# A change to a kernel

A Trainium2 kernel in raw Bass. Each change is traced through the code before it is run; then its result is given, and at the end why.

## The inputs

From the reference program:

~~~python
D_MODEL = 1024
BATCH = 1
SEQ = 128
DEPTH = 2
DEC_BATCH = 1
DEC_SEQ = 512
PAST_LEN = 128
GRID_W = 64
ROPE_BASE = 10000.0
EPS = 1e-6
Q_BLOCK = 128
DA_HEADS = 4
DA_DH = 64
DA_OUT = DA_HEADS * 2 * DA_DH
MLA_HEADS = 8
MLA_Q_RANK = 256
MLA_KV_RANK = 128
MLA_NOPE = 64
MLA_ROPE = 32
MLA_V = 64
MLA_OUT = MLA_HEADS * MLA_V
SWA_HEADS = 8
SWA_KV_HEADS = 2
SWA_DH = 64
WINDOW = 128
W_BLOCK = 128
SWA_OUT = SWA_HEADS * SWA_DH
IN_SIZES = (DA_OUT, DA_OUT, DA_OUT, MLA_Q_RANK, MLA_KV_RANK, MLA_ROPE,
            SWA_HEADS * SWA_DH, SWA_KV_HEADS * SWA_DH, SWA_KV_HEADS * SWA_DH)
IN_COLS = 3 * DA_OUT + MLA_Q_RANK + MLA_KV_RANK + MLA_ROPE + SWA_HEADS * SWA_DH + 2 * SWA_KV_HEADS * SWA_DH
N_EXPERTS = 16
EXPERT_FF = 1024
CAPACITY_FACTOR = 2
kernel_name = 'hybrid_flow_prefix_diffmla_swa_ec'
~~~

The reference program's inputs, by name, type and shape:

~~~text
x_prompt: float32 [1, 128, 1024]
x_sample: float32 [1, 512, 1024]
cache_da_k: float32 [1, 2, 128, 4, 128]
cache_da_v: float32 [1, 2, 128, 4, 128]
cache_mla_ckv: float32 [1, 2, 128, 128]
cache_mla_krope: float32 [1, 2, 128, 32]
cache_swa_k: float32 [1, 2, 128, 2, 64]
cache_swa_v: float32 [1, 2, 128, 2, 64]
c: float32 [1, 1024]
c_ctx: float32 [1024]
w_ada: float32 [2, 1024, 6144]
b_ada: float32 [2, 6144]
norm1: float32 [2, 1024]
norm2: float32 [2, 1024]
w_in: float32 [2, 1024, 2720]
da_lq1: float32 [2, 64]
da_lk1: float32 [2, 64]
da_lq2: float32 [2, 64]
da_lk2: float32 [2, 64]
da_subln: float32 [2, 128]
mla_q_norm: float32 [2, 256]
mla_w_qb: float32 [2, 256, 768]
mla_kv_norm: float32 [2, 128]
mla_w_kvb: float32 [2, 128, 1024]
swa_sink: float32 [2, 8]
w_gate: float32 [2, 1024, 3072]
w_br_da: float32 [2, 512, 1024]
w_br_mla: float32 [2, 512, 1024]
w_br_swa: float32 [2, 512, 1024]
w_o: float32 [2, 1024, 1024]
w_router: float32 [2, 1024, 16]
w_ff1: float32 [2, 16, 1024, 1024]
w_ff3: float32 [2, 16, 1024, 1024]
w_ff2: float32 [2, 16, 1024, 1024]
final_norm: float32 [1024]
~~~

## The kernel

This version passes the check below. Parts that the changes do not touch are left out, as marked.

~~~python
import math
from contextlib import ExitStack
import numpy as np
import concourse.bass as bass
from concourse import mybir
FP32 = mybir.dt.float32
FP32R = mybir.dt.float32r
ALU = mybir.AluOpType
ACT = mybir.ActivationFunctionType
AX = mybir.AxisListType
P = 128
D = 1024
KT = D // P
DEPTH = 2
NLAT, NPR, NCTX = 512, 128, 128
T = NLAT + NPR
TT = T // P
PRT = TT - 1
LT = NLAT // P
KEYS = NLAT + NCTX + NPR
# ... lines 21 to 24 left out
DA_H, DH = 4, 64
# ... lines 26 to 29 left out
IN_COLS = 3 * BR + QR + KVR + MROPE + SW_H * DH + 2 * SW_KV * DH
MLA_AT = 3 * BR
SWQ_AT = MLA_AT + QR + KVR + MROPE
SWK_AT = SWQ_AT + SW_H * DH
SWV_AT = SWK_AT + SW_KV * DH
NE, FF = 16, 1024
CAP_L, CAP_P = 2 * NLAT // NE, 2 * NPR // NE
CAP = CAP_L + CAP_P
# ... lines 38 to 43 stand in the diff
def _layout(parts):
    at, out = 0, {}
    for name, width in parts:
        out[name] = (at, at + width)
        at += width
    return out, at
CONST, CONST_COLS = _layout([
    ("ident", P), ("swap", P), ("swap32", MROPE), ("ones", P), ("mask_before", P), ("mask_after", P),
    ("iota", CAP_L), ("cos64", NLAT), ("sin64", NLAT), ("cos32", NLAT), ("sin32", NLAT)])
ROWS, NROWS = _layout([
    ("b_ada", 48), ("norm1", KT), ("norm2", KT), ("q_norm", 2), ("kv_norm", 1), ("subln", 1),
    ("final", KT), ("c", KT), ("c_ctx", KT)])
def shape_constants():
# ... lines 57 to 85 left out
    lam = np.array([[0.8 - 0.6 * math.exp(-0.3 * l) for l in range(DEPTH)]]).T
    lam = np.concatenate([lam, 1.0 - lam], axis=1).astype(np.float32)
# ... lines 88 to 90 left out
    def block(kind, c0, width=512):
# ... lines 92 to 122 left out
def _turns(parts):
    at, out = 0, {}
    for name, n in parts:
        out[name] = at
        at += n
    return out, at
# ... lines 129 to 135 stand in the diff
    ("pairs", 0)])
MM["combine_p"] = _mm_dense + PAIRS * PAIR_MM
MM_LAYER = MM["combine_p"] + 1
# ... lines 139 to 149 stand in the diff
NORM1_AT = 7
MM["norm1"] = MM["ada"] + NORM1_AT
SW_Q = [MM["mla_in"] + n for n in (4, 6, 8, 9)]
MLA_NORM = [MM["mla_in"] + n for n in (5, 7)]
DA_K = [MM["da_k_rot"] + 2 * m + 1 for m in range(4)]
DA_ROT = [MM["da_k_rot"] + (2 * m if m < 4 else 4 + m) for m in range(8)]
SW_K, SW_V = MM["sw_kv_rot"] + 2, MM["sw_kv_rot"] + 5
SW_ROT = [MM["sw_kv_rot"] + n for n in (0, 1, 3, 4, 6)]
H_TILES, H_AT = [], {}
def _h_tiles(name, turns, chunks, cols):
    H_AT[name] = len(H_TILES)
    for t_, c_, (c0, width) in zip(turns, chunks, cols):
        H_TILES.append((t_, c_, c0, width))
_four = [(m * P, P) for m in range(4)]
_h_tiles("da_q", [MM["da_q"] + m for m in range(4)], [FIRST["in"] + 2] * 4, _four)
_h_tiles("da_k", DA_K, [FIRST["in"] + 4] * 4, _four)
# ... lines 166 to 198 left out
def t_order(n, per_tile, every):
    p, o, at = {}, {}, 0
    for s in range(n + 2):
        if 1 <= s <= n:
            p[s - 1] = at
            at += 1
        if every and s >= per_tile + 3 and (s - 3) % per_tile == 0:
            o[(s - 3) // per_tile - 1] = at
            at += 1
    for t in range(TT):
        if t not in o:
# ... lines 210 to 221 stand in the diff
}
def build(nc, a):
    ctx = ExitStack()
    with ctx:
        place = {}
# ... lines 227 to 237 left out
        ctx.enter_context(nc.sbuf_tensor("arena", [P, ARENA], FP32))
        place["end"] = 0
        def sem(name):
            return ctx.enter_context(nc.semaphore(name))
# ... lines 242 to 248 left out
        pt = sb("pt", [P, 2, T])
# ... lines 250 to 254 left out
        rstd = tmp_r = sb("rstd", [P, T])
        const = sb("const", [P, CONST_COLS])
        rows = sb("rows", [NROWS, P])
        cols = sb("cols", [P, NROWS])
# ... lines 259 to 265 left out
        lam = sb("lam", [P, 8])
        ctx_in = sb("ctx_in", [P, 352])
        new_out = sb("new_out", [P, 512])
        stat = sb("stat", [P, 64])
# ... lines 270 to 278 left out
        def view(at, *shape):
            n = int(np.prod(shape))
            assert at + n <= SCRATCH, (at, shape)
            v = scratch[:, at:at + n]
            if len(shape) == 1:
                return v
            if len(shape) == 2:
                return v.rearrange("p (a b) -> p a b", b=shape[1])
            return v.rearrange("p (a b c) -> p a b c", b=shape[1], c=shape[2])
        ident = c_("ident")
        ones = c_("ones")
        da_q, da_k = view(0, 4, T), view(2560, 4, KEYS)
# ... lines 291 to 297 stand in the diff
        ml_q = [view(5120 + i * T, T) for i in range(2)]
        ml_k = [view(6400 + i * KEYS, KEYS) for i in range(2)]
        ml_otok = view(7936, TT, 512)
        ml_p = [view(10496 + i * T, T) for i in range(2)]
        ml_o = view(2048, 4, T)
        sw_q, sw_kraw = view(12288, 4, T), view(2560, KEYS)
        sw_k = view(3328, 2, KEYS)
        sw_v = view(4864, KEY_TILES, SW_KV * DH)
        sw_o = view(5632, 2, 512)
        sw_vraw = view(6656, T)
        sw_p = [view(6656 + i * 512, 512) for i in range(2)]
# ... lines 309 to 334 left out
        mm = [ctx.enter_context(nc.psum_tensor(f"mm{i}", [P, 1024], FP32)) for i in range(2)]
        tp = ctx.enter_context(nc.psum_tensor("tp", [P, 1024], FP32))
        oo = [ctx.enter_context(nc.psum_tensor(f"oo{i}", [P, 512], FP32)) for i in range(2)]
        slot_in = [sem(f"slot{i}_in") for i in range(RING)]
        chunks_free = sem("chunks_free")
        mm_full = [sem(f"mm{i}_full") for i in range(2)]
        mm_empty = [sem(f"mm{i}_empty") for i in range(2)]
        t_full, t_empty = sem("t_full"), sem("t_empty")
        o_full = [sem(f"o{i}_full") for i in range(2)]
        o_empty = [sem(f"o{i}_empty") for i in range(2)]
        const_in, x_in = sem("const_in"), sem("x_in")
        small_in, ctx_kin, ctx_vin, sw_vin, wr_in = (sem("small_in"), sem("ctx_kin"), sem("ctx_vin"),
                                                     sem("sw_vin"), sem("wr_in"))
        small_free, layer_free = sem("small_free"), sem("layer_free")
        cols_ready, silu_e, silu_ready, mod_ready = (sem("cols_ready"), sem("silu_e"), sem("silu_ready"),
                                                     sem("mod_ready"))
        lam_e, lam_e_done = sem("lam_e"), sem("lam_e_done")
        sq_ready, sq_used, var_ready, r0_ready = sem("sq_ready"), sem("sq_used"), sem("var_ready"), sem("r0_ready")
        scaled, h_ready = sem("scaled"), sem("h_ready")
# ... lines 354 to 359 stand in the diff
        c_normed, kr_ready, mq_roped = sem("c_normed"), sem("kr_ready"), sem("mq_roped")
        sw_kready, sw_roped = sem("sw_kready"), sem("sw_roped")
        sink_in, sink_e = sem("sink_in"), sem("sink_e")
        x_ready, sum_ready = sem("x_ready"), sem("sum_ready")
        x_spilled, x_back = sem("x_spilled"), [sem(f"x_back{i}") for i in range(2)]
        h_hi_ready, h_lo_ready = sem("h_hi_ready"), sem("h_lo_ready")
        dw_hi_ready, dw_ready, dw_used = sem("dw_hi_ready"), sem("dw_ready"), sem("dw_used")
        lg_ready, lg_e, aff_ready, pos_ready = sem("lg_ready"), sem("lg_e"), sem("aff_ready"), sem("pos_ready")
        hotp_ready, hot_ready, hotw_ready = sem("hotp_ready"), sem("hot_ready"), sem("hotw_ready")
        xhi_ready, xe_ready = sem("xhi_ready"), sem("xe_ready")
        w_hi_ready, w_ready, w_used = sem("w_hi_ready"), sem("w_ready"), sem("w_used")
        silu_out, hid_ready, hid_hi_ready = sem("silu_out"), sem("hid_ready"), sem("hid_hi_ready")
        ye_stored, ye_back, ye_done = sem("ye_stored"), sem("ye_back"), sem("ye_done")
        ye_hi_ready, aff_slot_ready = sem("ye_hi_ready"), sem("aff_slot_ready")
        y_ready, y_sent = sem("y_ready"), sem("y_sent")
        pe_waited = sem("pe_waited")
# ... lines 376 to 384 left out
        def wait_mm_full(eng, l, j, e=None):
            eng.wait_ge(mm_full[j % 2], mm_count(l, j, e))
        def wait_mm_empty(eng, l, j, e=None):
            eng.wait_ge(mm_empty[j % 2], mm_count(l, j, e))
        def wait_mm_read(eng, l, j, e=None):
            eng.wait_ge(mm_empty[j % 2], mm_count(l, j, e) + 1)
        def wait_t_full(eng, l, j, e=None):
            eng.wait_ge(t_full, t_count(l, j, e))
        def wait_t_empty(eng, l, j, e=None):
            eng.wait_ge(t_empty, t_count(l, j, e))
        def wait_t_read(eng, l, j, e=None):
            eng.wait_ge(t_empty, t_count(l, j, e) + 1)
        def wait_o_full(eng, l, j, e=None):
            eng.wait_ge(o_full[j % 2], o_count(l, j, e))
        def wait_o_empty(eng, l, j, e=None):
            eng.wait_ge(o_empty[j % 2], o_count(l, j, e))
# ... lines 401 to 414 left out
        def _(sp):
            sp.dma_start(const[:, :], a["const"]).then_inc(const_in, 16)
            sp.dma_start(tok[:, 0:LT, :], a["x_sample"][0].rearrange("(t p) c -> p t c", p=P)).then_inc(x_in, 16)
            sp.dma_start(tok[:, PRT, :], a["x_prompt"][0]).then_inc(x_in, 16)
            def chunk_source(l, kind, k0, c0, width):
# ... lines 420 to 424 left out
                w = {"ada": "w_ada", "in": "w_in", "gate": "w_gate", "br_da": "w_br_da",
                     "br_mla": "w_br_mla", "br_swa": "w_br_swa", "o": "w_o"}[kind]
                return a[w][l, r0:r0 + HALF * P, c0:c0 + width].rearrange("(k p) c -> p k c", p=P)
            def chunk_target(kind, slot, width):
                if kind == "qb":
                    return ring[slot][:, :, :].rearrange("p k c -> p (k c)")[:, 0:2 * MH * MQ].rearrange(
                        "p (k c) -> p k c", k=2)
# ... lines 432 to 438 stand in the diff
                                       ("subln", "da_subln", 1)):
                    lo, hi = ROWS[name]
                    sp.dma_start(rows[lo:hi, :], a[key][l].rearrange("(r c) -> r c", c=P)).then_inc(small_in, 16)
                for name, src in (("final", a["final_norm"]), ("c", a["c"][0]), ("c_ctx", a["c_ctx"])):
                    lo, hi = ROWS[name]
                    sp.dma_start(rows[lo:hi, :], src.rearrange("(r c) -> r c", c=P)).then_inc(small_in, 16)
                for i, key in enumerate(("da_lq1", "da_lk1", "da_lq2", "da_lk2")):
                    sp.dma_start(bc[:, i * DH:(i + 1) * DH], a[key][l].partition_broadcast(P)).then_inc(small_in, 16)
                sp.dma_start(bc[:, 4 * DH:4 * DH + SW_H], a["swa_sink"][l].partition_broadcast(P)).then_inc(small_in, 16)
                sp.dma_start(bc[:, 4 * DH + SW_H:], a["lam"][l].partition_broadcast(P)).then_inc(small_in, 16)
                def load(i):
                    kind, k0, c0, width = CHUNKS[i]
                    sp.wait_ge(chunks_free, l * LAYER_CHUNKS + (i + 1))
                    if i == FIRST["in"] + 2:
                        sp.dma_start(a["x_spill"], x[:, :, :]).then_inc(x_spilled, 16)
# ... lines 454 to 457 left out
                sp.wait_ge(layer_free, l + 1)
                sp.dma_start(da_ctx, a["cache_da_k"][0, l].rearrange("t h d -> t (h d)")).then_inc(ctx_kin, 16)
                sp.dma_start(ctx_in[:, 0:KVR], a["cache_mla_ckv"][0, l]).then_inc(ctx_kin, 16)
                sp.dma_start(ctx_in[:, KVR + MNOPE:KVR + MQ], a["cache_mla_krope"][0, l]).then_inc(ctx_kin, 16)
                sp.dma_start(ctx_in[:, 224:352], a["cache_swa_k"][0, l].rearrange("t h d -> t (h d)")).then_inc(ctx_kin, 16)
                sp.dma_start(da_v[:, LT, :], a["cache_da_v"][0, l].rearrange("t h d -> t (h d)")).then_inc(ctx_vin, 16)
                sp.dma_start(wr[:, :, :], a["w_router"][l].rearrange("(k p) e -> p k e", p=P)).then_inc(wr_in, 16)
                for i in range(FIRST["in"], FIRST["qb"] + 2):
                    load(i)
                for i in range(FIRST["qb"] + 2, N_DENSE):
                    if i == N_DENSE - 1:
                        wait_mm_full(sp, l, MM["sw_out"] + 14)
                        for n, tiles in enumerate((slice(0, 2), slice(2, KT))):
                            sp.dma_start(x[:, tiles, :], a["x_spill"][:, tiles, :]).then_inc(x_back[n], 16)
                    if i == FIRST["br_swa"] - 4:
                        wait_mm_full(sp, l, MM["mla_out"] + 1)
# ... lines 474 to 476 left out
                with sp.Fori(0, PAIRS) as e:
# ... lines 478 to 480 left out
                    for half, blocks in ((0, hidden), (1, hidden), (0, out), (1, out)):
                        for w, c0 in blocks:
                            for k0 in (0, HALF):
                                sp.wait_ge(chunks_free, l * LAYER_CHUNKS + e * PAIR_CHUNKS + (i + 1))
# ... lines 485 to 488 left out
            sp.wait_ge(y_ready, 2)
            sp.dma_start(a["y_sample"][0].rearrange("(t p) c -> p t c", p=P), tok[:, 0:LT, :]).then_inc(y_sent, 16)
            sp.dma_start(a["y_prompt"][0], tok[:, PRT, :]).then_inc(y_sent, 16)
            sp.wait_ge(y_sent, 32)
            sp.wait_ge(new_sent, DEPTH * NEW_STORES * 16)
            sp.wait_ge(v_sent, DEPTH * 2 * 16)
        @block.gpsimd
        def _(pool):
            pool.sem_inc(chunks_free, RING)
            pool.sem_inc(small_free, 1)
# ... lines 499 to 505 stand in the diff
                for n in range(24):
                    pool.wait_ge(w_ready, ada_part(l, n * UNITS + UNITS - 1))
                    pool.sem_inc(chunks_free, 1)
                consumed(MM["da_v"] + TT - 1, 2)
                consumed(MM["da_q"] + 3, 2)
# ... lines 511 to 523 left out
                with pool.Fori(0, PAIRS) as e:
                    for n in range(PAIR_CHUNKS):
                        pool.wait_ge(w_ready, pair_part(l, e, n * UNITS + UNITS - 1))
                        pool.sem_inc(chunks_free, 1)
        @block.tensor
        def _(pe):
# ... lines 530 to 603 left out
            def attention(l, n, score, tiles, p_ready, probs, v_of, width, tr, t_p, o_base, after):
                for s in range(n + 2):
                    if s < n:
                        score(s)
                    if 1 <= s <= n:
# ... lines 609 to 614 left out
                        last.then_inc(t_full, 1)
                    if s >= 2:
# ... lines 617 to 623 left out
                        last.then_inc(o_full[o % 2], 1)
                    after(s)
            def turn_outputs(l, j, o_tok, ready, n):
                pe.wait_ge(ready, n)
                wait_t_empty(pe, l, j)
                for k in range(4):
                    last = pe.transpose(tp[:, k * P:(k + 1) * P], o_tok[:, k * P:(k + 1) * P], ident)
                last.then_inc(t_full, 1)
            def latent_keys(t):
                return [(0, 512, 0), (512, T, 512)] if t < LT else [(T, KEYS, 0)]
            def window(t):
                lo, hi = max(t - 1, 0), min(t + 1, LT - 1)
                return lo, hi
            def window_tiles(t):
                if t == PRT:
# ... lines 639 to 645 stand in the diff
                pe.wait_ge(silu_ready, l + 1)
                for b in range(12):
                    j = ada_turn(b)
                    wait_mm_empty(pe, l, j)
                    for c in range(ADA_JOB):
                        m = ADA_JOB * b + c
                        pe.wait_ge(w_ready, ada_part(l, m))
                        for kk in range(UK):
                            k = c * UK + kk
                            for i, (a_, b_) in enumerate(((c_hi, w_lo), (c_lo, w_hi), (c_hi, w_hi))):
                                last = pe.matmul(mm[j % 2][0:2, 0:512], a_[:, k, :], b_[m % SPLITS][:, kk, :],
                                                 start=(k == 0 and i == 0), stop=(k == KT - 1 and i == 2))
                        last.then_inc(mm_full[j % 2] if c == ADA_JOB - 1 else w_used, 1)
# ... lines 659 to 662 left out
                wait_t_empty(pe, l, TR["ada"])
                pe.sem_inc(pe_waited, 1)
                for m in range(48):
                    last = pe.transpose(tp[:, 2 * m:2 * m + 2], ada_row[0:2, m * P:(m + 1) * P], ident[0:2, 0:2])
                last.then_inc(t_full, 1)
                pe.wait_ge(ctx_kin, l * 64 + 64)
                wait_t_empty(pe, l, TR["da_ctx"])
                for m in range(4):
                    last = pe.transpose(tp[:, m * P:(m + 1) * P], da_ctx[:, m * P:(m + 1) * P], ident)
                last.then_inc(t_full, 1)
                c = FIRST["in"]
                wait_chunks(l, c, 2)
                values(l, c, MM["da_v"], 0, 512, lambda k: pe.wait_ge(h_ready, l * 2 * KT + (k + 1)))
                def da_rotate(m):
                    src = da_q[:, m, 0:NLAT] if m < 4 else da_k[:, m - 4, 0:NLAT]
                    j = DA_ROT[m]
                    wait_mm_read(pe, l, MM["da_q"] + m if m < 4 else DA_K[m - 4])
                    wait_mm_empty(pe, l, j)
                    pe.matmul(mm[j % 2][:, 0:NLAT], c_("swap"), src, start=True, stop=True).then_inc(mm_full[j % 2], 1)
                for q in range(4):
                    product_h(l, q, (lambda k: pe.wait_ge(h_lo_ready, l * KT + (k + 1))) if q == 0 else None)
                for m in range(4):
                    da_rotate(m)
                    product_h(l, H_AT["da_k"] + m)
                for m in range(4, 8):
                    da_rotate(m)
                wait_t_empty(pe, l, TR["da_new"])
                for m in range(4):
                    last = pe.transpose(tp[:, m * P:(m + 1) * P], da_k[:, m, T:KEYS], ident)
                last.then_inc(t_full, 1)
                pe.wait_ge(da_roped, l + 1)
                wait_t_read(pe, l, TR["da_ctx"])
# ... lines 695 to 732 stand in the diff
                    wait_t_read(pe, l, TR["da"] + DA_TO[PRT])
                branch_out(l, FIRST["br_da"] - 2, MM["da_out"], da_q, da_turned, H_AT["da_gate"])
                wait_t_empty(pe, l, TR["mla_ctx"])
                pe.transpose(tp[:, 0:P], ctx_in[:, 0:KVR], ident)
                pe.transpose(tp[0:MQ, P:2 * P], ctx_in[:, KVR:KVR + MQ], ident).then_inc(t_full, 1)
# ... lines 738 to 751 left out
                pe.sem_inc(pe_waited, 1)
                pe.matmul(mm[j % 2][MNOPE:MQ, 0:NLAT], c_("swap32", slice(MNOPE, MQ)), ml_k[0][MNOPE:MQ, 0:NLAT],
                          start=True, stop=True).then_inc(mm_full[j % 2], 1)
                pe.wait_ge(c_normed, l * 2 + 2)
                wait_t_read(pe, l, TR["mla_ctx"])
# ... lines 757 to 1038 left out
        def _(act):
            def copy(out, in_, scale=1.0):
                return act.activation(out, in_, ACT.Copy, scale=scale)
# ... lines 1042 to 1063 left out
            def hi_of_tile(l, q):
                _, chunk, c0, width = H_TILES[q]
# ... lines 1066 to 1075 left out
            def gates(l, turn, turned, q0):
                for m in range(KT):
# ... lines 1078 to 1083 left out
                    act.activation(tmp[m % 2][:, :], mm[j % 2][:, 0:T], ACT.Exp, scale=-1.0).then_inc(mm_empty[j % 2], 1)
                    if m == 0:
                        turned()
            def exps(l, i0, i, j, out, width, sum_at):
                act.wait_ge(nm_ready, l * NM_LAYER + (i0 + i + 1))
# ... lines 1089 to 1095 stand in the diff
                act.wait_ge(lam_e, l + 1)
                act.activation(lam[:, 2:4], lam[:, 0:2], ACT.Exp).then_inc(lam_e_done, 1)
                def hi_of_ada(b):
                    for m in range(ADA_JOB * b, ADA_JOB * (b + 1)):
                        p = m - SPLITS
# ... lines 1101 to 1111 left out
                for b in range(12):
# ... lines 1113 to 1121 left out
                    copy(ada_row[0:2, b * 512:(b + 1) * 512], mm[j % 2][0:2, 0:512]).then_inc(mm_empty[j % 2], 1)
                shifts(l, 0, 0)
                wait_t_full(act, l, TR["da_ctx"])
                copy(da_k[:, :, NLAT:T], tp[:, 0:512].rearrange("p (m t) -> p m t", m=4)).then_inc(t_empty, 1)
# ... lines 1126 to 1130 left out
                for t in range(TT):
                    j = MM["da_v"] + t
                    wait_mm_full(act, l, j)
                    copy(da_v[:, t if t < LT else PRT + 1, :], mm[j % 2][:, 0:512]).then_inc(mm_empty[j % 2], 1)
                for m in range(4):
# ... lines 1136 to 1142 stand in the diff
                        hi_of_tile(l, 4 + m + 1)
                    wait_mm_full(act, l, j)
                    copy(da_k[:, m, 0:NLAT], mm[j % 2][:, 0:NLAT])
                    copy(da_k[:, m, T:KEYS], mm[j % 2][:, NLAT:T]).then_inc(mm_empty[j % 2], 1)
                wait_mm_read(act, l, MM["da_v"] + TT - 1)
                act.dma_start(a["new_da_v"][0, l].rearrange("t h d -> t (h d)"), da_v[:, PRT + 1, :]).then_inc(v_sent, 16)
                wait_t_full(act, l, TR["da_new"])
                copy(new_out[:, :], tp[:, 0:512]).then_inc(t_empty, 1)
                wait_t_read(act, l, TR["da_new"])
                act.dma_start(a["new_da_k"][0, l].rearrange("t h d -> t (h d)"), new_out[:, :]).then_inc(new_sent, 16)
                def turn_probs(l, j, i, n):
                    wait_t_full(act, l, j)
                    copy(pt[:, i % 2, 0:n * P], tp[:, 0:n * P]).then_inc(t_empty, 1)
                def turn_out_da(t):
# ... lines 1157 to 1180 stand in the diff
                act.drain()
                act.activation(da_r0, da_r0, ACT.Exp, scale=-0.5).then_inc(rs_done, 1)
                gates(l, MM["da_out"], lambda: [turn_out_da(t) for t in range(TT)], H_AT["da_gate"])
                act.wait_ge(merged_ready, l * 3 + 1)
                act.wait_ge(v_sent, l * 32 + 16)
                wait_t_full(act, l, TR["mla_ctx"])
                copy(ckv[:, NLAT:T], tp[:, 0:P])
                copy(ml_k[0][MNOPE:MQ, NLAT:T], tp[MNOPE:MQ, P:2 * P]).then_inc(t_empty, 1)
                for m in range(2):
# ... lines 1190 to 1192 left out
                    copy(cq[:, m, :], mm[j % 2][:, 0:T]).then_inc(mm_empty[j % 2], 1)
# ... lines 1194 to 1197 left out
                copy(ckv[:, T:KEYS], mm[j % 2][:, NLAT:T]).then_inc(mm_empty[j % 2], 1)
# ... lines 1199 to 1202 left out
                copy(ml_k[0][MNOPE:MQ, T:KEYS], mm[j % 2][MNOPE:MQ, NLAT:T]).then_inc(mm_empty[j % 2], 1)
# ... lines 1204 to 1220 left out
                for t in range(KEY_TILES):
                    j = MM["mla_v"] + t
                    wait_mm_full(act, l, j)
                    copy(ml_v[:, t, :], mm[j % 2][:, 0:512]).then_inc(mm_empty[j % 2], 1)
                wait_t_full(act, l, TR["mla_new"])
                act.wait_ge(new_sent, l * NEW_STORES * 16 + 16)
                copy(new_out[:, 0:P + MROPE], tp[:, 0:P + MROPE]).then_inc(t_empty, 1)
                wait_t_read(act, l, TR["mla_new"])
                act.dma_start(a["new_mla_ckv"][0, l], new_out[:, 0:P]).then_inc(new_sent, 16)
                act.dma_start(a["new_mla_krope"][0, l], new_out[:, P:P + MROPE]).then_inc(new_sent, 16)
                def head_in(hd, piece):
                    j = mla_prep(hd, piece)
                    wait_mm_full(act, l, j)
                    if piece == 0:
                        copy(ml_q[hd % 2][0:MQ, :], mm[j % 2][0:MQ, 0:T], MQ ** -0.5).then_inc(mm_empty[j % 2], 1)
                    else:
                        copy(ml_k[hd % 2][0:MNOPE, :], mm[j % 2][0:MNOPE, 0:KEYS]).then_inc(mm_empty[j % 2], 1)
                head_in(0, 0)
                head_in(0, 1)
                for s in range(MLA_N + 2):
                    if s < MLA_N:
                        hd, t = divmod(s, TT)
                        if 1 <= t <= 2 and hd < MH - 1:
                            head_in(hd + 1, t - 1)
                        width = T if t < LT else P
# ... lines 1246 to 1252 stand in the diff
                        turn_probs(l, TR["mla"] + MLA_TP[s - 1], s - 1, 5 if (s - 1) % TT < LT else 1)
                def mla_turned():
                    for t in range(TT):
                        wait_t_full(act, l, TR["mla"] + MLA_TO[t])
                        copy(ml_o[:, :, t * P:(t + 1) * P],
                             tp[:, 0:512].rearrange("p (m t) -> p m t", m=4)).then_inc(t_empty, 1)
                wait_o_full(act, l, OO["mla"] + MLA_N - 1)
# ... lines 1260 to 1263 left out
                copy(sw_kraw[:, NLAT:T], tp[:, 0:P]).then_inc(t_empty, 1)
# ... lines 1265 to 1268 left out
                copy(sw_kraw[:, T:KEYS], mm[j % 2][:, NLAT:T]).then_inc(mm_empty[j % 2], 1)
                j = SW_V
                wait_mm_full(act, l, j)
                copy(sw_vraw, mm[j % 2][:, 0:T]).then_inc(mm_empty[j % 2], 1)
                wait_t_full(act, l, TR["sw_vt"])
                copy(sw_v[:, 0:LT, :], tp[:, 0:NLAT].rearrange("p (t c) -> p t c", c=P))
                copy(sw_v[:, PRT + 1, :], tp[:, NLAT:T]).then_inc(t_empty, 1)
                wait_t_read(act, l, TR["sw_vt"])
                act.dma_start(a["new_swa_v"][0, l].rearrange("t h d -> t (h d)"), sw_v[:, PRT + 1, :]).then_inc(v_sent, 16)
                wait_t_full(act, l, TR["sw_new"])
                act.wait_ge(new_sent, l * NEW_STORES * 16 + 48)
                copy(new_out[:, 0:P], tp[:, 0:P]).then_inc(t_empty, 1)
                wait_t_read(act, l, TR["sw_new"])
                act.dma_start(a["new_swa_k"][0, l].rearrange("t h d -> t (h d)"), new_out[:, 0:P]).then_inc(new_sent, 16)
                def win_tiles(t):
                    return 1 if t == PRT else min(t + 1, LT - 1) - max(t - 1, 0) + 2
                for s in range(SW_N + 2):
                    if s < SW_N:
                        t, hd = divmod(s, SW_H)
                        width = win_tiles(t) * P
# ... lines 1289 to 1295 stand in the diff
                            act.wait_ge(sink_in, l * TT + (t + 1))
                            act.activation(stat[:, 40:48], stat[:, 32:40], ACT.Exp).then_inc(sink_e, 1)
                    elif s % 2 == 0 and s <= SW_N:
                        turn_probs(l, TR["sw"] + SW_TP[s - 1], s - 1, win_tiles((s - 1) // SW_H))
                    for t in range(TT):
                        if s == SW_H * (t + 1) + 3:
                            wait_t_full(act, l, TR["sw"] + SW_TO[t])
                            copy(sw_q[:, :, t * P:(t + 1) * P],
                                 tp[:, 0:512].rearrange("p (m t) -> p m t", m=4)).then_inc(t_empty, 1)
                def sw_turned():
                    wait_t_full(act, l, TR["sw"] + SW_TO[PRT])
                    copy(sw_q[:, :, PRT * P:T], tp[:, 0:512].rearrange("p (m t) -> p m t", m=4)).then_inc(t_empty, 1)
                wait_o_full(act, l, OO["sw"] + SW_N - 1)
# ... lines 1309 to 1315 left out
                act.activation(aff[:, :, :], aff[:, :, :], ACT.Exp).then_inc(lg_e, 1)
                for t in range(TT):
                    wait_t_full(act, l, TR["h_tok"] + t)
                    copy(tok[:, t, :], tp[:, :]).then_inc(t_empty, 1)
# ... lines 1320 to 1423 left out
        def _(dve):
            def tt(out, in0, in1, op):
                return dve.tensor_tensor(out, in0, in1, op)
            def ts(out, in0, s1, op0, s2=None, op1=None):
                if op1 is None:
                    return dve.tensor_scalar(out, in0, s1, None, op0)
                return dve.tensor_scalar(out, in0, s1, s2, op0, op1)
            def stt(out, in0, s, in1, op0, op1):
                return dve.scalar_tensor_tensor(out=out, in0=in0, scalar=s, in1=in1, op0=op0, op1=op1)
# ... lines 1433 to 1465 left out
            def lo_of_tile(l, q):
                _, chunk, c0, width = H_TILES[q]
# ... lines 1468 to 1472 left out
            def merge(l, turn, first, q0):
                for m in range(KT):
# ... lines 1475 to 1491 left out
                    dve.sem_inc(mm_empty[j % 2], 1)
                dve.sem_inc(merged_ready, 1)
            def neg_max(l, j, width, at):
                wait_mm_full(dve, l, j)
                return dve.tensor_reduce(stat[:, at:at + 1], mm[j % 2][:, 0:width], AX.X, ALU.max, negate=True)
            def turn_probs(l, j, i, n):
                wait_t_full(dve, l, j)
                dve.tensor_copy(pt[:, i % 2, 0:n * P], tp[:, 0:n * P]).then_inc(t_empty, 1)
            for t in range(TT):
                dve.wait_ge(t_full, t + 1)
                dve.tensor_copy(x[:, :, t * P:(t + 1) * P],
                                tp[:, :].rearrange("p (k t) -> p k t", k=KT)).then_inc(t_empty, 1)
            dve.memset(ctx_in[:, :], 0.0)
# ... lines 1505 to 1511 stand in the diff
                dve.sem_inc(t_empty, 1)
                dve.sem_inc(cols_ready, 1)
                dve.wait_ge(silu_e, l + 1)
                ts(silu_t[:, :], silu_t[:, :], 1.0, ALU.add)
                dve.drain()
                dve.reciprocal(silu_t[:, :], silu_t[:, :])
                dve.drain()
                for g, name in enumerate(("c", "c_ctx")):
                    lo, hi = ROWS[name]
                    tt(silu_t[:, g * KT:(g + 1) * KT], silu_t[:, g * KT:(g + 1) * KT], cols[:, lo:hi], ALU.mult)
# ... lines 1522 to 1529 left out
                dve.tensor_reduce(lam[:, 0:2], bc[:, 0:4 * DH].rearrange("p (g d) -> p g d", g=2)[:, :, 0:DH],
                                  AX.X, ALU.add).then_inc(lam_e, 1)
# ... lines 1532 to 1547 left out
                wait_t_full(dve, l, TR["ada"])
                tt(mod[:, :, :], tp[:, 0:96].rearrange("p (m g) -> p m g", g=2),
                   cols[:, b0:b0 + 48].unsqueeze(2).to_broadcast([P, 48, 2]), ALU.add).then_inc(t_empty, 1)
# ... lines 1551 to 1560 left out
                wait_mm_full(dve, l, MM["da_v"] + TT - 1)
# ... lines 1562 to 1565 left out
                for q in range(1, 5):
                    lo_of_tile(l, q)
                for m in range(8):
                    dst = da_q[:, m, 0:NLAT] if m < 4 else da_k[:, m - 4, 0:NLAT]
                    last = rope(l, DA_ROT[m], dst, slice(0, P), c_("cos64"), c_("sin64"), tmp[m % 2])
# ... lines 1571 to 1601 stand in the diff
                dve.wait_ge(rs_done, l + 1)
                tt(da_ss, da_ss, da_r0, ALU.mult)
                dve.drain()
                tt(da_ss, da_ss, da_r0, ALU.mult)
                dve.drain()
# ... lines 1607 to 1612 stand in the diff
                    r_ = da_r0[:, t * DA_H:(t + 1) * DA_H]
                    tt(o_, o_, r_.unsqueeze(2).to_broadcast([P, DA_H, P]), ALU.mult).then_inc(o_ready, 1)
                merge(l, MM["da_out"], True, H_AT["da_gate"])
                for q in range(1, 6):
                    lo_of_tile(l, H_AT["mla_in"] + q)
                refine_rstd(l, MLA_NORM[0], 1, QR)
                for m in range(2):
                    last = stt(cq[:, m, :], cq[:, m, :], col("q_norm", m), rstd[:, :], ALU.mult, ALU.mult)
# ... lines 1621 to 1629 left out
                wait_t_read(dve, l, TR["mla_ctx"])
# ... lines 1631 to 1644 left out
                def mla_keep(i):
                    hd, t = divmod(i, TT)
                    o = OO["mla"] + i
                    s0 = 16 + i % 8
# ... lines 1649 to 1718 left out
                        turn_probs(l, TR["sw"] + SW_TP[s - 1], s - 1, win_tiles((s - 1) // SW_H))
# ... lines 1720 to 1791 left out
                lo, _ = CONST["iota"]
# ... lines 1793 to 1938 left out
def kernel(**inputs):
# ... lines 1940 to 1942 left out
    table, lam = shape_constants()
# ... lines 1944 to 1955 left out
~~~

## The check

Each version is built for the chip and then run in the instruction-level simulator with its race detector on. The run must end, and the outputs must be finite and agree with the reference within bounds. A version can fail by a data race, a semaphore race, a deadlock, NaN or inf, wrong values, a read of memory that it has not written, or a refusal by the build. The simulator fills memory that was never written with NaN and refuses most reads of bytes that still belong to an earlier tile. The race detector takes semaphore waits and drains, with what follows from them, as order. Queue order serves between TensorE's matmuls and transposes, except in the row-tile case below; on another engine it does not order a compute instruction's write after an earlier compute instruction's read, whatever the distance. It also counts as data races, when nothing orders them, two engines on one PSUM bank and 32-partition quadrant, reads included; two matmuls from different row tiles of one tiling mode into one bank and quadrant; and two Pool instructions in which different Q7 cores both read or both write the same 16 partitions, the cores being counted from each operand's start partition. A wait on an engine's compute instruction covers its earlier compute instructions. Most reads of SBUF or PSUM bytes last written under another tensor's name are refused, padding included.

## Change 1, to the kernel above

~~~diff
--- before.py
+++ after.py
@@ -38,6 +38,7 @@
 PAIRS = NE // 2
 SLOTS_P = NE * CAP_P
 NEG = -1.0e30
+BIG = 3.0e38
 RING = 6
 HALF = 4
 CHUNK = HALF * 512
@@ -129,7 +130,7 @@
 DA_N, SW_N, MLA_N = TT * DA_H, TT * SW_H, TT * MH
 PAIR_MM, PAIR_T, PAIR_O = 8, 4, 8
 MM, _mm_dense = _turns([
-    ("ada", 13), ("da_v", TT), ("da_q", 4), ("da_k_rot", 12), ("da_s", 2 * DA_N),
+    ("ada", 13), ("da_v", TT), ("da_q", 4), ("da_k_rot", 12), ("da_s", 2),
     ("da_out", 16), ("mla_in", 10), ("kr_rot", 1), ("mla_v", KEY_TILES),
     ("mla_heads", MLA_N + 3 * MH), ("mla_out", 16), ("sw_kv_rot", 7),
     ("sw_s", SW_N), ("sw_out", 16), ("o", 8), ("norm2", 1), ("router", 1), ("gather_p", 2),
@@ -139,11 +140,11 @@
 MM_USES = [(MM_LAYER + 1) // 2, MM_LAYER // 2]
 T_BEFORE = TT
 TR, _t_dense = _turns([
-    ("cols", 1), ("ada", 1), ("da_ctx", 1), ("da_new", 1), ("da", DA_N + TT), ("mla_ctx", 1), ("mla_new", 1),
+    ("cols", 1), ("ada", 1), ("da_ctx", 1), ("da_new", 1), ("da", 1 + TT), ("mla_ctx", 1), ("mla_new", 1),
     ("mla", MLA_N + TT), ("sw_ctx", 1), ("sw_vt", 1), ("sw_new", 1), ("sw", SW_N + TT), ("lg", 1), ("aff", 1), ("h_tok", TT),
     ("pos", 1), ("hot_p", 1), ("pairs", 0)])
 T_LAYER = _t_dense + PAIRS * PAIR_T
-OO, _o_dense = _turns([("da", DA_N), ("mla", MLA_N), ("sw", SW_N), ("pairs", 0)])
+OO, _o_dense = _turns([("da", 2), ("mla", MLA_N), ("sw", SW_N), ("pairs", 0)])
 O_LAYER = _o_dense + PAIRS * PAIR_O
 O_USES = [O_LAYER // 2, O_LAYER // 2]
 assert O_LAYER % 2 == 0 and _o_dense % 2 == 0
@@ -210,12 +211,12 @@
             o[t] = at
             at += 1
     return p, o
-DA_TP, DA_TO = t_order(DA_N, DA_H, False)
+DA_TO = [1 + t for t in range(TT)]
 SW_TP, SW_TO = t_order(SW_N, SW_H, True)
 MLA_TP, MLA_TO = t_order(MLA_N, MH, False)
 NEW_STORES = 4
 SMALL_LOADS = 15
-NM_LAYER = 2 * DA_N + MLA_N + SW_N
+NM_LAYER = MLA_N + SW_N
 PER_LAYER = {
     "sq_ready": 2 * KT + 3, "sq_used": 2 * (KT - 1) + 1, "var_ready": 4, "r0_ready": 4,
     "scaled": 2 * KT, "h_ready": 2 * KT,
@@ -291,7 +292,10 @@
         da_v = view(5632, KEY_TILES, 512)
         da_o = view(12288, TT, 512)
         da_ss, da_r0 = view(14848, DA_N), view(14880, DA_N)
-        da_p = [[view(9728 + (2 * i + m) * T, T) for m in range(2)] for i in range(2)]
+        da_p1 = [view(8704 + i * T, T) for i in range(3)]
+        da_p2 = [view(8704 + (3 + i) * T, T) for i in range(2)]
+        da_s1, da_nm, da_s2, da_c = view(14912, DA_N), view(14944, 2, 2), view(14952, 2), view(14960, 2)
+        da_zero = view(14968, 1)
         da_ctx = view(0, 512)
         cq, ckv = view(0, 2, T), view(1280, KEYS)
         ml_v = view(2048, KEY_TILES, 512)
@@ -354,6 +358,9 @@
         da_roped, da_kctx_sent, nm_ready, p_mixed = (sem("da_roped"), sem("da_ctx_done"), sem("nm_ready"),
                                                      sem("p_mixed"))
         new_ready, new_sent, v_sent = sem("new_ready"), sem("new_sent"), sem("v_sent")
+        da_scored, da_moved, da_exped = sem("da_scored"), sem("da_moved"), sem("da_exped")
+        da_turned_p, da_copied = sem("da_turned_p"), sem("da_copied")
+        da_valued, da_kept = sem("da_valued"), sem("da_kept")
         ss_ready, o_ready = sem("ss_ready"), sem("o_ready")
         rs_ln, rs_done = sem("rs_ln"), sem("rs_done")
         e_ready, merged_ready = sem("e_ready"), sem("merged_ready")
@@ -432,7 +439,7 @@
                 if kind == "kvb":
                     return ring[slot][:, :, :].rearrange("p k c -> p (k c)")[:, 0:MH * (MNOPE + MV)]
                 return ring[slot][:, :, 0:width]
-            with sp.Fori(0, DEPTH) as l:
+            for l in range(DEPTH):
                 sp.wait_ge(small_free, l + 1)
                 for name, key, per in (("b_ada", "b_ada", 48), ("norm1", "norm1", KT), ("norm2", "norm2", KT),
                                        ("q_norm", "mla_q_norm", 2), ("kv_norm", "mla_kv_norm", 1),
@@ -499,7 +506,7 @@
             for s in (*mm_empty, t_empty, *o_empty):
                 pool.sem_inc(s, 1)
             pool.sem_inc(ye_stored, 32)
-            with pool.Fori(0, DEPTH) as l:
+            for l in range(DEPTH):
                 def consumed(turn, n, e=None):
                     wait_mm_full(pool, l, turn, e)
                     pool.sem_inc(chunks_free, n)
@@ -639,7 +646,7 @@
                     return 1
                 lo, hi = window(t)
                 return hi - lo + 2
-            with pe.Fori(0, DEPTH) as l:
+            for l in range(DEPTH):
                 pe.wait_ge(small_in, l * SMALL_LOADS * 16 + SMALL_LOADS * 16)
                 wait_t_empty(pe, l, TR["cols"])
                 pe.transpose(tp[:, 0:NROWS], rows[:, :], ident[0:NROWS, 0:NROWS]).then_inc(t_full, 1)
@@ -695,38 +702,50 @@
                 pe.wait_ge(ctx_vin, l * 16 + 16)
                 wait_mm_read(pe, l, MM["da_v"] + TT - 1)
                 wait_mm_read(pe, l, MM["da_v"] + TT - 2)
-                def da_score(i, m):
+                for b in range(2):
+                    wait_mm_empty(pe, l, MM["da_s"] + b)
+                    wait_o_empty(pe, l, OO["da"] + b)
+                    pe.sem_inc(mm_full[b], 1)
+                    pe.sem_inc(o_full[b], 1)
+                wait_t_empty(pe, l, TR["da"])
+                pe.sem_inc(t_full, 1)
+                def da_tiles(i):
+                    return list(range(5)) if i // DA_H < LT else [PRT + 1]
+                def da_score(i):
                     t, hd = divmod(i, DA_H)
-                    j = MM["da_s"] + 2 * i + m
-                    r = slice(m * DH, (m + 1) * DH)
-                    wait_mm_empty(pe, l, j)
-                    for lo, hi, at in latent_keys(t):
-                        last = pe.matmul(mm[j % 2][:, at:at + hi - lo], da_q[r, hd, t * P:(t + 1) * P],
-                                         da_k[r, hd, lo:hi], start=True, stop=True)
-                    last.then_inc(mm_full[j % 2], 1)
-                for s in range(DA_N + 2):
-                    i = s - 2
+                    if i > 0:
+                        pe.wait_ge(da_moved, l * 2 * DA_N + 2 * i)
+                    parts = latent_keys(t)
+                    for lo, hi, at in parts:
+                        for m in range(2):
+                            r = slice(m * DH, (m + 1) * DH)
+                            last = pe.matmul(mm[m][:, at:at + hi - lo], da_q[r, hd, t * P:(t + 1) * P],
+                                             da_k[r, hd, lo:hi], start=True, stop=True)
+                            if (lo, hi, at) == parts[-1]:
+                                last.then_inc(da_scored, 1)
+                for s in range(DA_N + 3):
                     if s < DA_N:
-                        da_score(s, 0)
-                    if i >= 0:
-                        n_tiles = 5 if i // DA_H < LT else 1
+                        da_score(s)
+                    if 2 <= s < DA_N + 2:
+                        i = s - 2
                         pe.wait_ge(p_mixed, l * DA_N + (i + 1))
-                        wait_t_empty(pe, l, TR["da"] + DA_TP[i])
-                        for b in range(n_tiles):
-                            last = pe.transpose(tp[:, b * P:(b + 1) * P], da_p[i % 2][0][:, b * P:(b + 1) * P], ident)
-                        last.then_inc(t_full, 1)
-                    if s < DA_N:
-                        da_score(s, 1)
-                    if i >= 0:
+                        if i > 0:
+                            pe.wait_ge(da_copied, l * DA_N + i)
+                        for b in range(len(da_tiles(i))):
+                            last = pe.transpose(tp[:, b * P:(b + 1) * P], da_p1[i % 3][:, b * P:(b + 1) * P], ident)
+                        last.then_inc(da_turned_p, 1)
+                    if s >= 3:
+                        i = s - 3
                         t, hd = divmod(i, DA_H)
-                        o = OO["da"] + i
-                        wait_t_read(pe, l, TR["da"] + DA_TP[i])
-                        wait_o_empty(pe, l, o)
-                        for b in range(n_tiles):
-                            last = pe.matmul(oo[o % 2][:, 0:P], pt[:, i % 2, b * P:(b + 1) * P],
-                                             da_v[:, b if t < LT else PRT + 1, hd * P:(hd + 1) * P],
-                                             start=(b == 0), stop=(b == n_tiles - 1))
-                        last.then_inc(o_full[o % 2], 1)
+                        pe.wait_ge(da_copied, l * DA_N + i + 1)
+                        if i >= 2:
+                            pe.wait_ge(da_kept, l * DA_N + i - 1)
+                        tiles = da_tiles(i)
+                        for b, tile in enumerate(tiles):
+                            last = pe.matmul(oo[i % 2][:, 0:P], pt[:, i % 2, b * P:(b + 1) * P],
+                                             da_v[:, tile, hd * P:(hd + 1) * P],
+                                             start=(b == 0), stop=(b == len(tiles) - 1))
+                        last.then_inc(da_valued, 1)
                 def da_turned():
                     for t in range(TT):
                         turn_outputs(l, TR["da"] + DA_TO[t], da_o[:, t, :], o_ready, l * 3 * TT + (t + 1))
@@ -1089,7 +1108,7 @@
                 wait_mm_full(act, l, j)
                 act.activation(out, mm[j % 2][:, 0:width], ACT.Exp, bias=stat[:, sum_at:sum_at + 1],
                                accum_out=stat[:, sum_at + 16:sum_at + 17])
-            with act.Fori(0, DEPTH) as l:
+            for l in range(DEPTH):
                 act.wait_ge(cols_ready, l + 1)
                 lo, hi = ROWS["c"][0], ROWS["c_ctx"][1]
                 act.activation(silu_t[:, :], cols[:, lo:hi], ACT.Exp, scale=-1.0).then_inc(silu_e, 1)
@@ -1136,7 +1155,7 @@
                     j = MM["da_q"] + m
                     hi_of_tile(l, m + 1)
                     wait_mm_full(act, l, j)
-                    copy(da_q[:, m, :], mm[j % 2][:, 0:T], DH ** -0.5).then_inc(mm_empty[j % 2], 1)
+                    copy(da_q[:, m, :], mm[j % 2][:, 0:T], -(DH ** -0.5)).then_inc(mm_empty[j % 2], 1)
                 for m in range(4):
                     j = DA_K[m]
                     if m < 3:
@@ -1157,24 +1176,33 @@
                     wait_t_full(act, l, TR["da"] + DA_TO[t])
                     copy(da_q[:, :, t * P:(t + 1) * P], tp[:, 0:512].rearrange("p (m t) -> p m t", m=4),
                          lam[:, 7:8]).then_inc(t_empty, 1)
-                def keep_squares(i):
-                    o = OO["da"] + i
-                    wait_o_full(act, l, o)
-                    act.activation(rstd[:, 0:P], oo[o % 2][:, 0:P], ACT.Square, accum_out=da_ss[:, i:i + 1])
+                def da_exps(i):
+                    width = T if i // DA_H < LT else P
+                    for m in range(2):
+                        act.wait_ge(da_moved, l * 2 * DA_N + (2 * i + m + 1))
+                        p_ = (da_p1[i % 3] if m == 0 else da_p2[i % 2])[:, 0:width]
+                        total = da_s1[:, i:i + 1] if m == 0 else da_s2[:, i % 2:i % 2 + 1]
+                        act.activation(p_, p_, ACT.Exp, bias=da_nm[:, i % 2, m:m + 1], scale=-1.0, accum_out=total)
+                        act.drain()
+                        act.sem_inc(da_exped, 1)
+                def da_copy(i):
+                    width = T if i // DA_H < LT else P
+                    act.wait_ge(da_turned_p, l * DA_N + i + 1)
+                    if i >= 2:
+                        act.wait_ge(da_valued, l * DA_N + i - 1)
+                    copy(pt[:, i % 2, 0:width], tp[:, 0:width]).then_inc(da_copied, 1)
+                def da_squares(i):
+                    act.wait_ge(da_valued, l * DA_N + i + 1)
+                    act.activation(rstd[:, 0:P], oo[i % 2][:, 0:P], ACT.Square, accum_out=da_ss[:, i:i + 1])
                     act.drain()
                     act.sem_inc(ss_ready, 1)
-                for s in range(DA_N + 3):
+                for s in range(DA_N + 4):
+                    if s >= 4:
+                        da_squares(s - 4)
+                    if s < DA_N:
+                        da_exps(s)
                     if 2 <= s < DA_N + 2:
-                        turn_probs(l, TR["da"] + DA_TP[s - 2], s - 2, 5 if (s - 2) // DA_H < LT else 1)
-                    if s >= 3:
-                        keep_squares(s - 3)
-                    if s < DA_N:
-                        width = T if s // DA_H < LT else P
-                        for m in range(2):
-                            j = MM["da_s"] + 2 * s + m
-                            exps(l, 0, 2 * s + m, j, da_p[s % 2][m][:, 0:width], width, 2 * (s % 4) + m)
-                            act.drain()
-                            act.sem_inc(mm_empty[j % 2], 1)
+                        da_copy(s - 2)
                 hi_of_tile(l, H_AT["da_gate"])
                 act.wait_ge(rs_ln, l + 1)
                 act.activation(da_r0, da_ss, ACT.Ln)
@@ -1246,7 +1274,7 @@
                         j = mla_s(s)
                         if 1 <= s and s % 2 == 0:
                             turn_probs(l, TR["mla"] + MLA_TP[s - 1], s - 1, 5 if (s - 1) % TT < LT else 1)
-                        exps(l, 2 * DA_N, s, j, ml_p[s % 2][:, 0:width], width, s % 8)
+                        exps(l, 0, s, j, ml_p[s % 2][:, 0:width], width, s % 8)
                         act.drain()
                         act.sem_inc(mm_empty[j % 2], 1)
                     elif s % 2 == 0 and s <= MLA_N:
@@ -1289,7 +1317,7 @@
                         j = MM["sw_s"] + s
                         if 1 <= s and s % 2 == 0:
                             turn_probs(l, TR["sw"] + SW_TP[s - 1], s - 1, win_tiles((s - 1) // SW_H))
-                        exps(l, 2 * DA_N + MLA_N, s, j, sw_p[s % 2][:, 0:width], width, hd)
+                        exps(l, MLA_N, s, j, sw_p[s % 2][:, 0:width], width, hd)
                         act.drain()
                         act.sem_inc(mm_empty[j % 2], 1)
                         if hd == SW_H - 1:
@@ -1505,7 +1533,7 @@
             dve.drain()
             dve.sem_inc(x_ready, 1)
             dve.sem_inc(layer_free, 1)
-            with dve.Fori(0, DEPTH) as l:
+            for l in range(DEPTH):
                 wait_t_full(dve, l, TR["cols"])
                 dve.tensor_copy(cols[:, :], tp[:, 0:NROWS])
                 dve.drain()
@@ -1571,31 +1599,54 @@
                     if m < 3:
                         lo_of_tile(l, H_AT["da_k"] + m + 1)
                 last.then_inc(da_roped, 1)
+                dve.memset(da_zero, 0.0)
+                dve.drain()
+                def da_move(i):
+                    width = T if i // DA_H < LT else P
+                    for m in range(2):
+                        dve.wait_ge(da_scored, l * 2 * DA_N + (2 * i + m + 1))
+                        if m == 0 and i >= 3:
+                            dve.wait_ge(da_turned_p, l * DA_N + i - 2)
+                        if m == 1 and i >= 2:
+                            dve.wait_ge(p_mixed, l * DA_N + i - 1)
+                        dve.tensor_tensor_reduce((da_p1[i % 3] if m == 0 else da_p2[i % 2])[:, 0:width],
+                                                 mm[m][:, 0:width], da_zero.to_broadcast([P, width]), 1.0, BIG,
+                                                 ALU.add, ALU.min, da_nm[:, i % 2, m:m + 1]).then_inc(da_moved, 1)
                 def mix(i):
                     width = T if i // DA_H < LT else P
-                    s0 = 16 + 2 * (i % 4)
-                    for m in range(2):
-                        wait_mm_read(dve, l, MM["da_s"] + 2 * i + m)
-                    dve.reciprocal(stat[:, s0:s0 + 2], stat[:, s0:s0 + 2])
+                    dve.wait_ge(da_exped, l * 2 * DA_N + 2 * (i + 1))
+                    c = slice(i % 2, i % 2 + 1)
+                    dve.reciprocal(da_c[:, c], da_s2[:, c])
                     dve.drain()
-                    p1, p2 = da_p[i % 2][0][:, 0:width], da_p[i % 2][1][:, 0:width]
-                    ts(p2, p2, stat[:, s0 + 1:s0 + 2], ALU.mult, lam[:, 5:6], ALU.mult)
+                    stt(da_c[:, c], da_c[:, c], lam[:, 5:6], da_s1[:, i:i + 1], ALU.mult, ALU.mult)
                     dve.drain()
-                    stt(p1, p1, stat[:, s0:s0 + 1], p2, ALU.mult, ALU.add).then_inc(p_mixed, 1)
+                    p1, p2 = da_p1[i % 3][:, 0:width], da_p2[i % 2][:, 0:width]
+                    stt(p1, p2, da_c[:, c], p1, ALU.mult, ALU.add).then_inc(p_mixed, 1)
                 def da_keep(i):
                     t, hd = divmod(i, DA_H)
-                    o = OO["da"] + i
-                    dve.wait_ge(ss_ready, l * DA_N + (i + 1))
-                    dve.tensor_copy(da_o[:, t, hd * P:(hd + 1) * P], oo[o % 2][:, 0:P]).then_inc(o_empty[o % 2], 1)
-                for s in range(DA_N + 3):
+                    dve.wait_ge(ss_ready, l * DA_N + i + 1)
+                    dve.tensor_copy(da_o[:, t, hd * P:(hd + 1) * P], oo[i % 2][:, 0:P]).then_inc(da_kept, 1)
+                for s in range(DA_N + 4):
                     if s < DA_N:
-                        for m in range(2):
-                            neg_max(l, MM["da_s"] + 2 * s + m, T if s // DA_H < LT else P, 2 * (s % 4) + m)\
-                                .then_inc(nm_ready, 1)
+                        da_move(s)
+                    if s == DA_N:
+                        for b in range(2):
+                            dve.sem_inc(mm_empty[b], 1)
                     if 1 <= s <= DA_N:
                         mix(s - 1)
-                    if s >= 3:
-                        da_keep(s - 3)
+                    if s >= 4:
+                        da_keep(s - 4)
+                dve.wait_ge(da_copied, l * DA_N + DA_N)
+                dve.wait_ge(ss_ready, l * DA_N + DA_N)
+                dve.drain()
+                for b in range(2):
+                    dve.sem_inc(o_empty[b], 1)
+                dve.sem_inc(t_empty, 1)
+                dve.reciprocal(da_s1, da_s1)
+                dve.drain()
+                for _ in range(2):
+                    tt(da_ss, da_ss, da_s1, ALU.mult)
+                    dve.drain()
                 lo_of_tile(l, H_AT["da_gate"])
                 ts(da_ss, da_ss, 1.0 / P, ALU.mult, EPS, ALU.add).then_inc(rs_ln, 1)
                 dve.drain()
@@ -1607,6 +1658,8 @@
                 ts(da_ss, da_ss, -0.5, ALU.mult, 1.5, ALU.add)
                 dve.drain()
                 tt(da_r0, da_r0, da_ss, ALU.mult)
+                dve.drain()
+                tt(da_r0, da_r0, da_s1, ALU.mult)
                 dve.drain()
                 for t in range(TT):
                     o_ = da_o[:, t, :].rearrange("p (h d) -> p h d", h=DA_H)
~~~

### Trace

1. Hunks in order.
- `BIG` is added.
- `da_s` in `MM` goes from 40 turns to 2, `da` in `TR` to 1+TT, `da` in `OO` to 2.
- `DA_TO` becomes 1..5; `NM_LAYER` loses 2·DA_N.
- New scratch views: `da_p1` (3), `da_p2` (2), `da_s1`, `da_nm`, `da_s2`, `da_c`, `da_zero`.
- Seven new semaphores.
- `Fori` over layers becomes `range` on all five engines.
- PE: one-off turn waits; `da_score` writes `mm[0]` and `mm[1]`; transposes go into `tp`, value matmuls into `oo[i%2]`.
- ACT: `da_q` scale negated; `da_exps`, `da_copy`, `da_squares`; `exps` offsets for MLA and SWA.
- DVE: `da_move`, new `mix`, `da_keep`, turn releases, `da_s1` scaling of `da_ss` and `da_r0`.

2. Turn counts. DA_N = 20. `MM` drops 38 and `OO` drops 18, both even, so every `j % 2` is kept and the `O_LAYER` assert holds. `MM["da_s"]` = 13+5+4+12 = 34, so `+b` maps to buffer b. `OO["da"]` = 0. PE increments `mm_full[b]`, `o_full[b]` and `t_full` once, and DVE increments the matching empties once. NM offsets 0 and MLA_N match `NM_LAYER`. The counts balance.

3. Layout. `da_v` spans 5632 to 5632+6·512 = 8704. `da_p1` spans 8704..10624 and `da_p2` 10624..11904, below `da_o` at 12288. `da_ss` is 14848..14868, `da_r0` 14880..14900, `da_s1` 14912..14932, `da_nm` 14944..14948, `da_s2` 14952..14954, `da_c` 14960..14962, `da_zero` 14968. These views do not overlap one another. The SCRATCH constant is left out.

4. PSUM writes in `da_score`. m=0 uses rows 0:64 into `mm[0]`, m=1 rows 64:128 into `mm[1]`. The two row tiles land in different tensors. Across i, `da_moved >= 2i` waits for both DVE reads of i−1. DVE reads `mm[m]` after `da_scored >= 2i+m+1`. The increment sits on the last part of each m, and matmuls complete in order (the Trainium skill, "TensorE: Matmul & The Clock Gate"), so the first part is covered. `mm[0]` being read while m=1 writes `mm[1]` involves different banks.

5. `da_p1` and `da_p2`. For `da_move(3)`, m=0 overwrites `da_p1[0]` after `da_turned_p >= 1`, which marks the transposes of i=0; those followed `p_mixed >= 1`. For `da_move(2)`, m=1 waits `p_mixed >= 1`, the read of `da_p2[0]` in `mix(0)`. ACT's exps wait on `da_moved`; `mix` waits `da_exped >= 2(i+1)`; PE waits on `p_mixed`. The chain is complete.

6. `da_nm[:, i%2, m]` is written by `da_move(i)` and read as bias by `da_exps(i-2)`. `mix(i-2)` at DVE step i−1 waits `da_exped >= 2(i-1)` before `da_move(i)` issues, which closes it.

7. Does ACT's write of `da_s2[:, i%2]` in `da_exps(i)`, m=1, race the reciprocal in `mix(i-2)`? ACT waits `da_moved >= 2i+2`. That instruction follows the drains in `mix(i-2)`. Ordered.

8. `da_c[:, i%2]`: the reciprocal in `mix(i)` writes it, and the last `stt` of `mix(i-2)` reads it as a scalar. The two drains of `mix(i-1)` lie between them, so the write is ordered after the read.

9. `tp` and `pt`. Transposes of i wait `da_copied >= i`, the read of `tp` for i−1. `da_copy(i)` waits `da_turned_p >= i+1` and `da_valued >= i-1`, which is the matmul of i−2 reading `pt[:, i%2]`. The value matmul waits `da_copied >= i+1`. All three are ordered.

10. `oo[i%2]`. The matmul of i waits `da_kept >= i-1` (the DVE copy of i−2, which followed `ss_ready`). ACT squares after `da_valued >= i+1`, and DVE copies after `ss_ready >= i+1`, so no two engines share the bank. `rstd[:, 0:P]` writes have a drain between them.

11. Deadlock, with a middle trip. PE step 5: score(5) needs move(4), DVE step 4; transpose(3) needs mix(3), DVE step 4, and copy(2), ACT step 4; value(2) needs keep(0), DVE step 4. DVE step 4: move(4) needs score(4) and `da_turned_p >= 2` (PE step 3); mix(3) needs exps(3), ACT step 3; keep(0) needs squares(0), ACT step 4. ACT step 4: squares(0) needs value(0), PE step 3; exps(4) needs move(4); copy(2) needs PE step 4 and value(0). Every wait points to an earlier step or an earlier instruction. On the last trips, value(19) at PE step 22 needs keep(17) at DVE step 21, then squares(19) and keep(19) run at step 23. No cycle.

12. Releases. `dve.sem_inc(mm_empty[b], 1)` at s = 20 has no drain directly ahead of it. The Trainium skill ("PSUM — Partial Sum Buffer") warns that a sequencer increment is no completion signal. The last `mm` reads are `da_move(19)` at step 19, and `mix(18)` follows in that same step with `dve.drain()`. The reads have therefore finished. `o_empty` and `t_empty` are raised after `da_copied >= 20`, `ss_ready >= 20` and a drain. The closing `reciprocal(da_s1, da_s1)` follows that same drain.

13. Semaphore races. `pe.sem_inc(mm_full[b])` can fire ahead of pending matmuls. `wait_mm_empty` for turns 34 and 35 needs the reads of 32 and 33, which followed their full increments, so the counts are in order. `wait_mm_full(dve, MM["da_v"]+TT-1)` and similar waits come earlier in that chain. Waits such as pool's `consumed` on earlier turns are also met by later increments in monotone order, each by the same counted increment. `da_scored`, `da_moved`, `da_copied` and `da_kept` each have a single engine incrementing them in order. ACT's first `turn_out_da` waits for the second `t_full` of this group, which PE raises only after DVE's `t_empty`.

14. Start of the phase. The region 8704..11904 is written by `da_move(0)` after `da_scored`, which follows `da_roped`. The old `da_p` began at 9728, so 8704..9728 is newly used here, as is 14912..14969. The views on lines 309 to 334 are left out, and so are the weight-split and gate prefetch buffers. `hi_of_tile(l, H_AT["da_gate"])` comes after the loop on both ACT and DVE.

15. Arithmetic. Negated q passes linearly through rope, so scores are −s. The minimum of (−s+0), seeded with `BIG`, is −max s. `Exp(scale=-1, bias)` gives exp(s − max). c = lam5·s1/s2, and p = p1 + c·p2 = s1·(true mix). The output is scaled by s1. `da_ss` is divided by s1² before EPS, and `da_r0` gets one more 1/s1. This matches the old result. Each `da_s1` column is written once per layer by `accum_out`, the same form used for `da_ss`.

16. Operands. `tensor_tensor_reduce` takes one PSUM input, spanning two banks at width 640, and one SBUF broadcast. The final `stt` has two SBUF inputs, both from partition 0. The Trainium skill does not say how `tensor_tensor_reduce` orders its arguments, or whether the increment falls after its accumulator write. `da_zero` is memset and drained before its first read. The inner `Fori` loops over pairs remain, now with constant l.

17. Weighing. No certain fault shows in the printed lines. The riskiest new accesses are the undrained `mm_empty` release, closed by the drain in `mix(18)`, and the three-slot `da_p1` reuse, closed by `dve.wait_ge(da_turned_p, l * DA_N + i - 2)`. The remaining risk lies in unseen scratch views and the new instruction. The forecast is a pass.

Verdict before the run: it passes the check (chance of passing: 66 in 100).

### Result

The version passed the check. It also gave the right result on a Trainium2 chip.

## Why change 1 passed

A near version failed with a data race:

~~~text
PsumBankConflict: PSUM bank conflict (core 0): DVE READ(oo0) and the earlier Activation READ(oo0) both use PSUM bank 6, partitions 0-31, and nothing orders them: the earlier instruction is Activation instruction #144 and engine DVE is only synchronized with Activation instructions through #142.
Prior Instruction I-13014 : ACT Activation wait:S[da_valued]>=1 out=[dt.float32@rstd_69_set:[[640, 128], [1, 128]], dt.float32@scratch_58_set+14848:[[15872, 128], [1, 1]]] in=[dt.float32@oo0_set:[[512, 128], [1, 128]], 0, 1, 0] func=ActivationFunctionType.Square 
[cut]
~~~

From that version to this one:

~~~diff
--- before.py
+++ after.py
@@ -740,5 +740,4 @@
                         pe.wait_ge(da_copied, l * DA_N + i + 1)
                         if i >= 2:
-                            pe.wait_ge(ss_ready, l * DA_N + i - 1)
                             pe.wait_ge(da_kept, l * DA_N + i - 1)
                         tiles = da_tiles(i)
@@ -1626,5 +1625,5 @@
                 def da_keep(i):
                     t, hd = divmod(i, DA_H)
-                    dve.wait_ge(da_valued, l * DA_N + i + 1)
+                    dve.wait_ge(ss_ready, l * DA_N + i + 1)
                     dve.tensor_copy(da_o[:, t, hd * P:(hd + 1) * P], oo[i % 2][:, 0:P]).then_inc(da_kept, 1)
                 for s in range(DA_N + 4):
~~~

The most exposed place is `oo[i % 2][:, 0:P]`, which ACT reads in `da_squares` and DVE reads in `da_keep`. The check counts two engines on one PSUM bank and quadrant as a race, reads included. The Trainium skill ("PSUM — Partial Sum Buffer") agrees: a ScalarE read overlapping a VectorE read on one bank and quadrant raises `PSUM_COLLISION`.

The line that keeps it right is `dve.wait_ge(ss_ready, l * DA_N + i + 1)`. ACT raises `ss_ready` after the Square and `act.drain()`, so the copy starts once ACT has left the bank.

The near version waited on `da_valued` there, the count ACT itself waits for, so both readers were released together. Its message names "DVE READ(oo0)" against the ACT Square I-13014, with `da_valued>=1` and output at scratch offset 14848. That is `da_ss[:, 0:1]`, so i = 0. The DVE side is likely the copy in `da_keep(0)`.

PE's `ss_ready` wait could go, because `da_kept >= l * DA_N + i - 1` now implies ACT's read of i−2 has finished. The kernel before the change had the same `ss_ready` wait in `da_keep`. The near version on a chip: not run.

The trace in hindsight. Step 10 decided it: DVE copies after `ss_ready >= i+1`, so ACT and DVE never share the bank. Step 17 ranked two other accesses above this one.

Step 6 holds: `da_exps(i-2)` is the earlier reader of the slot that `da_move(i)` overwrites, and the wait cited does close it. What `da_move(i)` writes is then read by `da_exps(i)`.

Step 14 slips in two details. After the loop DVE calls `lo_of_tile(l, H_AT["da_gate"])`; only ACT calls `hi_of_tile`. And `da_move(0)` writes only `da_p1[0]` and `da_p2[0]`, not all of 8704..11904; later moves write the rest. Neither changes the order.

Step 14 rested on left-out views, step 3 on the unprinted SCRATCH, step 16 on the unknown `tensor_tensor_reduce`. The pass settles these for the build and the simulator. The chip run shows right values.

To carry over. When a rewrite gives a PSUM tile new semaphores and both ScalarE and VectorE read it, check that the second reader waits on the first reader's completion, not only on the matmul that filled the bank.
